# A change to a kernel

A Trainium2 kernel in raw Bass. Each change is traced through the code before it is run; then its result is given, and at the end why.

## The inputs

From the reference program:

~~~python
D_MODEL = 1024
BATCH = 1
SEQ = 1024
DEPTH = 2
DEC_BATCH = 1
DEC_SEQ = 32
PAST_LEN = 512
CHUNK = 64
Q_BLOCK = 128
D_HEAD = 64
H_A = (D_MODEL // 2) // D_HEAD
B_WIDTH = D_MODEL // 2
G_B = 4
B_CHUNK = 128
H_C = (D_MODEL // 2) // D_HEAD
KV_C = max(1, H_C // 4)
H_IDX = 4
D_IDX = 64
TOPK_MAX = 256
D_D = D_MODEL // 2
CONV_W = 3
D_FF = 4 * D_MODEL
N_EVEN = (DEPTH + 1) // 2
N_ODD = DEPTH // 2
EPS = 1e-6
NEG = -1e30
EVEN_SPLITS = (H_A * D_HEAD, H_A * D_HEAD, H_A * D_HEAD, B_WIDTH, B_WIDTH)
ODD_SPLITS = (H_C * D_HEAD, KV_C * D_HEAD, KV_C * D_HEAD, H_IDX * D_IDX, D_IDX, H_IDX, D_D, D_D, D_D)
EVEN_IN = sum(EVEN_SPLITS)
ODD_IN = sum(ODD_SPLITS)
MIX_OUT = H_A * D_HEAD + B_WIDTH
kernel_name = 'hybrid_streaming_encoder_step'
_drawn_inputs = setup_inputs
def setup_inputs(seed: int = 0) -> dict:
    key = jax.random.key(seed)
    ks = iter(jax.random.split(key, 32))
    def nrm(shape, scale=1.0):
        return jax.random.normal(next(ks), shape, jnp.float32) * scale
    def gain(shape):
        return 1.0 + 0.05 * nrm(shape)
    return {
        'x_prompt': nrm((BATCH, SEQ, D_MODEL)),
        'x_sample': nrm((DEC_BATCH, DEC_SEQ, D_MODEL)),
        'cache_a_k': nrm((N_EVEN, DEC_BATCH, PAST_LEN, H_A, D_HEAD)),
        'cache_a_v': nrm((N_EVEN, DEC_BATCH, PAST_LEN, H_A, D_HEAD)),
        'cache_c_k': nrm((N_ODD, DEC_BATCH, PAST_LEN, KV_C, D_HEAD)),
        'cache_c_v': nrm((N_ODD, DEC_BATCH, PAST_LEN, KV_C, D_HEAD)),
        'cache_c_kidx': nrm((N_ODD, DEC_BATCH, PAST_LEN, D_IDX)),
        'state_d_conv': nrm((N_ODD, DEC_BATCH, CONV_W - 1, D_D)),
        'norm_mix_g': gain((DEPTH, D_MODEL)),
        'norm_ffn_g': gain((DEPTH, D_MODEL)),
        'w_in_even': nrm((N_EVEN, D_MODEL, EVEN_IN), D_MODEL ** -0.5),
        'gq_a': gain((N_EVEN, D_HEAD)),
        'gk_a': gain((N_EVEN, D_HEAD)),
        'g_b': gain((N_EVEN, B_WIDTH)),
        'ws_b': nrm((N_EVEN, G_B, B_CHUNK, B_CHUNK), B_CHUNK ** -0.5),
        'bs_b': gain((N_EVEN, G_B, B_CHUNK)),
        'w_out_even': nrm((N_EVEN, MIX_OUT, D_MODEL), MIX_OUT ** -0.5),
        'w_in_odd': nrm((N_ODD, D_MODEL, ODD_IN), D_MODEL ** -0.5),
        'gq_c': gain((N_ODD, D_HEAD)),
        'gk_c': gain((N_ODD, D_HEAD)),
        'conv_w_d': nrm((N_ODD, CONV_W, D_D), CONV_W ** -0.5),
        'w_out_odd': nrm((N_ODD, MIX_OUT, D_MODEL), MIX_OUT ** -0.5),
        'w_ffn1': nrm((DEPTH, D_MODEL, D_FF), D_MODEL ** -0.5),
        'w_ffn2': nrm((DEPTH, D_FF, D_MODEL), D_FF ** -0.5),
    }
def setup_inputs(seed=0):
    import zlib
    import numpy as np
    out = dict(_drawn_inputs(seed))
    spreads = {}
    factors = {'gq_a': 4.208, 'gq_c': 8.0}
    for name, (base, spread) in spreads.items():
        noise = np.random.default_rng([zlib.crc32(name.encode()), seed]).standard_normal(out[name].shape)
        drawn = base * np.exp(spread * noise) if base else spread * noise
        out[name] = __import__('jax').numpy.asarray(drawn.astype(out[name].dtype))
    for name, factor in factors.items():
        out[name] = (out[name] * factor).astype(out[name].dtype)
    return out
~~~

## The kernel

This version passes the check below. Parts that the changes do not touch are left out, as marked.

~~~python
from contextlib import ExitStack
import concourse.bass as bass
from concourse import mybir
F32 = mybir.dt.float32
F32R = mybir.dt.float32r
BF16 = mybir.dt.bfloat16
I32 = mybir.dt.int32
ALU = mybir.AluOpType
ACT = mybir.ActivationFunctionType
P = 128
D = 1024
KT = D // P
TP, TS = 1024, 32
NT = TP + TS
NTT = 9
NCH, CH = 3, NT // 3
FF = 4096
PAST = 512
# ... lines 19 to 50 left out
SC_S = sum(P * (b + 1) for b in range(2, 8))
def tok(i):
    return i * P, (P if i < 8 else TS)
def build_encoder(nc, dram):
    ctx = ExitStack()
    with ctx:
        base = (nc.sbuf_base + 31) // 32 * 32
        def at(name, offset, shape, dtype=F32):
            return nc.alloc_sbuf_tensor_at(name, shape, dtype, offset=base + offset)
        def sem(name):
            return ctx.enter_context(nc.semaphore(name))
        ZB = NT * 4
        o_z = 0
        o_h = o_z + NZ * ZB
        o_w = o_h + 2 * KT * ZB
        o_e = o_w + 6 * UN * 4
        o_f = o_e + (SC_S + PAST + TS) * 4
        Z = at("Z", o_z, [P, NZ, NT])
        xT = at("xT", o_z, [P, KT, NT])
        hid = at("hid", o_h + 4 * ZB, [P, 2, 2, 2, NT], F32R)
        rbuf = at("rbuf", o_h + 12 * ZB, [P, 2, NT])
        hz = at("hz", o_z + KT * ZB, [P, 6, 2, NT], F32R)
        sqt = at("sqt", o_z + 20 * ZB, [P, NT])
        h = at("h", o_h, [P, KT, 2, NT], F32R)
        stage = at("stage", o_w, [P, 2, UN])
        w_sp = at("w_sp", o_w + 2 * UN * 4, [P, 2, 2, UN], F32R)
        xtok = at("xtok", o_h, [P, NTT, D])
        rstd = at("rstd", o_e, [P, NT])
        ident = at("ident", o_f, [P, P])
        ones = at("ones", o_f + 512, [P, P])
        spread = at("spread", o_f + 1024, [P, P])
        gv = at("gv", o_f + 1536, [P, 64])
        eps = at("eps", o_f + 1792, [P, 1])
        wi = at("wi", o_f + 1824, [P, NTT, 4])
# ... lines 85 to 90 stand in the diff
        vbs = at("vbs", o_e + 13952, [P, 512])
        r_q = Z[:, 20, :]
        r_k = at("r_k", o_e + 5760, [P, NT])
        ktok = at("ktok", o_z + 16 * ZB, [P, 8, 512])
        kts = at("kts", o_e + 9856, [P, 512])
        spread4e = at("spread4e", o_e + 9984, [P, 4, P])
        sg = [at(f"sg{i}", o, [P, 2, QC]) for i, o in enumerate([o_z + EV * ZB + 4096 * i for i in range(4)] + [o_h + 61440])]
        kept = [at(f"kept{i}", o_h + 18432 + 8224 * i, [P, 2, 2 * QC + 3]) for i in range(2)]
        stay = [at(f"stay{i}", o_h + 36864 + 4096 * i, [P, 2, QC]) for i in range(2)]
        wT = [at("wT0", o_z + 20 * ZB, [P, 2, QC]), at("wT1", o_e + 13952, [P, 2, QC])]
        ident_r, dneg_r = (at(n, o_e + 11904 + 512 * i, [P, P], F32R) for i, n in enumerate(("ident_r", "dneg_r")))
        kpt = at("kpt", o_h + 36864, [P, PT, 512])
        kpT = at("kpT", o_h + 45056, [P, 4, PAST])
        vpt = at("vpt", o_h + 53248, [P, PT, 512])
        dneg = at("dneg", o_e + 5248, [P, P])
        wsb = at("wsb", o_e + 5760, [P, 4, P])
        wsT = at("wsT", o_e + 7808, [P, 4, P])
        sgt = at("sgt", o_e + 16000, [P, 4, P])
        bsr = at("bsr", o_e + 9856, [1, 512])
        score = at("score", o_e, [P, SC_S + PAST + TS])
        PS = ctx.enter_context(nc.psum_tensor("PS", [P, 8, 512], F32))
        def psz(j):
            s = 3 * (j % 2)
            return PS[:, s:s + 3, 0:CH]
        def tri3(a):
            return a.rearrange("p (c n) -> p c n", c=NCH)
        spill = nc.dram_tensor("x_spill", [P, KT * NT], F32).ap()
        w_stage = [sem("w_stage0"), sem("w_stage1")]
        w_hi_done = sem("w_hi_done")
        w_split = sem("w_split")
# ... lines 121 to 172 left out
        def gemm_tile(pe, j, slot, nk, wcol, wstep, m, rhs, dj2=0, blk=None, between=None, at_k=5, ks=range(KT)):
# ... lines 174 to 176 left out
            for i, k in enumerate(ks[:nk]):
# ... lines 178 to 181 left out
                for n, (a, b) in enumerate(((0, 0), (0, 1), (1, 0))):
# ... lines 183 to 189 left out
        def gemm_in_unit(pe, u, j, widths=(P, P), du=0, dj2=0, blk=None, rhs=lambda k, b: h[:, k, b, :]):
            pe.wait_ge(w_split, u + 1 + du)
            for t, m in enumerate(widths):
                gemm_tile(pe, j + t, u % 2, KT, t * P, 256, m, rhs, dj2,
                          blk if t == 0 else None)
        def pe_ffn(pe, u0, j0, blkh, c0, times):
# ... lines 196 to 202 left out
            pe.matmul(PS[:, 6, 0:TS], ones[:, :], rstd[:, TP:NT], start=True, stop=True).then_inc(ss_done, 1)
# ... lines 204 to 218 left out
        def act_ffn(act, ch, j0, c0, times):
            for i, (b, c, n) in enumerate(((6, 0, 512), (7, 512, 512), (6, TP, TS))):
# ... lines 221 to 304 left out
        xss = at("xss", o_f + 1824, [P, 2, NTT])
# ... lines 306 to 332 left out
        def dve_x_diag(dve, ch):
            dve.wait_ge(xss_done, NTT + 1)
            ch.link(dve.reciprocal(xss[:, 0, :], xss[:, 1, :]))
            for i in range(NTT):
                dve.tensor_scalar(diag[:, i, :], ident[:, :], xss[:, 0, i:i + 1], None, ALU.mult).then_inc(xd_done, 1)
# ... lines 338 to 346 left out
        def act_n2(act):
# ... lines 348 to 359 left out
            for i, (b, c, n) in enumerate(((6, 0, 512), (7, 512, 512), (6, TP, TS))):
# ... lines 361 to 366 left out
        def dve_n2(dve):
# ... lines 368 to 399 left out
            for i, (a, b) in enumerate(((0, TP), (TP, NT))):
# ... lines 401 to 407 left out
        def pe_n2_tail(pe):
            pe.wait_ge(n2_root, 1)
            pe.matmul(PS[:, 6, 0:TS], ones[:, :], rstd[:, TP:NT], start=True, stop=True).then_inc(n2_sum, 1)
        def act_mix(act, b, slots, done, count, stored, bytes_):
            act.wait_ge(done, count)
            act.wait_ge(stored, bytes_)
            if b == 4:
                act.wait_ge(y_done, 28)
            for k, s in enumerate(slots):
                act.activation(h[:, k, 0, :], Z[:, s, :], ACT.Copy).then_inc(hi_done, 1)
            act.wait_ge(h_ready, 8 * b + 8)
            act.dma_start(xT[:, :, :].rearrange("p k n -> p (k n)"), spill).then_inc(x_back, 16)
        def dve_mix(dve, b, slots):
            for k, s in enumerate(slots):
# ... lines 422 to 438 left out
        def pe_sums(pe, tiles, j, q0):
            pe.wait_ge(set_free[j % 2], j // 2)
            for t, x in enumerate(tiles):
# ... lines 442 to 446 left out
        def dve_spread4(dve, ch, x):
            ch.link(dve.memset(x[:, :, :], 0.0))
            for t in range(4):
                r = slice(32 * t, 32 * t + 32)
# ... lines 451 to 482 left out
        def pe_turn(pe, bank, s, i):
            c0, m = tok(i)
            for t in range(4):
                mm = pe.transpose(PS[0:m, bank, t * P:(t + 1) * P], Z[:, s + t, c0:c0 + m], ident[:, :])
# ... lines 487 to 528 left out
        def pe_ws(pe):
            pe.wait_ge(ws_in, 32)
            pe.wait_ge(vb_read, NTT)
            for g in range(4):
                mm = pe.transpose(PS[:, 6, g * P:(g + 1) * P], wsb[:, g, :], ident[:, :])
# ... lines 534 to 701 left out
        def pe_stick(pe):
# ... lines 703 to 705 left out
            for t in range(4):
                for i in range(PT):
                    mm = pe.transpose(PS[:, 4 + t, i * P:(i + 1) * P], kpt[:, i, t * P:(t + 1) * P], ident[:, :])
# ... lines 709 to 727 left out
        def pe_z(pe, s):
            b, ps, k0, w = STEPS[s]
            z = zps(s)
            for n, p in enumerate(ps):
                for e in range(2):
                    r = slice(64 * e, 64 * e + 64)
# ... lines 734 to 741 left out
        def pe_sample_z(pe, s):
            own = newest(s)
            z = zps(s)
            for p in range(4):
                q = slice(TS * p, TS * p + TS)
                for e in range(2):
                    r = slice(64 * e, 64 * e + 64)
                    if own:
                        pe.matmul(z[q, e, 0:TS], Z[r, EQ + p, TP:NT], Z[r, EK + p, TP:NT],
                                  start=True, stop=True, skip_group_check=True)
                    else:
                        mm = pe.matmul(z[q, e, :], Z[r, EQ + p, TP:NT], kpT[r, p, :],
                                       start=True, stop=True, skip_group_check=True)
            if own:
                for p in range(4):
                    for e in range(2):
                        mm = pe.matmul(z[TS * p:TS * p + TS, e, 0:TS], dneg[0:TS, 0:TS], ident[0:TS, 0:TS],
                                       start=False, stop=True, skip_group_check=True)
            mm.then_inc(a_z, 1)
        def pe_w_turns(pe, s, e):
# ... lines 762 to 765 left out
            for c in range(0, n, P):
                m = min(P, n - c)
                mm = pe.transpose(PS[0:m, 4 + e, c:c + P], sg[s % 5][:, e, c:c + m], ident[:, :])
            mm.then_inc(a_tn[e], 1)
        def pe_w_v(pe, s):
# ... lines 771 to 775 left out
            for n, p in enumerate(ps):
# ... lines 777 to 797 left out
        def dve_stick(dve, ch):
            for x, y in ((ident_r, ident), (dneg_r, dneg)):
# ... lines 800 to 860 left out
        kpTc = r2("kpTc", 33792, [P, 2, PAST])
        vptc = r2("vptc", 37888, [P, PT, P])
        m01 = r2("m01", 44032, [P, 2, 256])
        sel = Z[:, 6:9, 0:D]
        cinp = r2("cinp", 46080, [P, 4, NT + 4])
        st = r2("st", 63040, [P, 4, 72])
        yc = at("yc", o_z + OC * ZB, [P, NT + 2])
        ytap = at("ytap", o_z + (OC + 2) * ZB, [P, NT + 2])
        zslot = lambda name, s, shape: at(name, o_z + s * ZB, shape)
        qi = zslot("qi", 15, [P, 2, NT])
        kiD = zslot("kiD", 13, [P, NT])
        kipt = zslot("kipt", 14, [P, PT, P])
        kipT = at("kipT", o_z + 14 * ZB + 2112, [P, PAST])
        kitok = zslot("kitok", 17, [P, NTT, HD])
        reach = at("reach", o_z + 6 * ZB, [P, SC_S + PAST + TS], BF16)
        pT = [at(f"pT{i}", o, [P, D]) for i, o in enumerate((o_z + 6 * ZB, o_z + 6 * ZB + 4096,
                                                             o_z + OH * ZB, o_z + OH * ZB + 4096))]
        kS = Z[:, 8, :]
        kip_in, kid_in, kid_cp = sem("kip_in"), sem("kid_in"), sem("kid_cp")
        i_tp, i_rd = sem("i_tp"), sem("i_rd")
        i_mm, i_relu, i_acc = sem("i_mm"), sem("i_relu"), sem("i_acc")
        ki_out, out_c = sem("ki_out"), sem("out_c")
        kptc = zslot("kptc", 7, [P, 2, PT, P])
        sel_done = sem("sel_done")
        spread5 = zslot("spread5", 9, [P, 5, P])
        O_SQ = [17, 18, 19, 20, 9]
        r_o = Z[:, 10, :]
        OT = [0, 1, 2, 3, 4, 5, 13, 14, 15, 16, 17, 18, 19, 20, 9, 10, 11, 12]
        OJ = [J_OIN + j for j in (0, 1, 2, 3, 4, 5, 6, 7, 8, 9, 11, 12, 13, 14, 20, 21, 22, 23)]
        cand_set, act_count = sem("cand_set"), sem("act_count")
# ... lines 891 to 896 stand in the diff
        NPAIR = 36
        BLOCKS = [0, 1, 2, 3, 4, 5, 6, 7, 8]
        ROWS = [P] * 6 + [TS]
        SC0 = [SCORE0[b] for b in range(2, 8)] + [SC_S]
        SCN = [P * (b + 1) for b in range(2, 8)] + [PAST + TS]
        ACT_BLOCKS, DVE_BLOCKS = (5, 4, 3), (2, 1, 6, 0)
        def banks(b, n, m):
            return PS[0:m, b:b + 2, :].rearrange("p b n -> p (b n)")[:, 0:n]
        def act_z_evac(act, j0, s0, n, func):
            Zf = Z[:, :, :].rearrange("p s n -> p (s n)")
            with act.Fori(0, n // 2) as i:
                for t in range(2):
                    act.wait_ge(job_done, j0 + t + 1 + i * 2)
                    dst = Zf[:, bass.ds(i * (2 * NT) + (s0 + t) * NT, NT)]
                    act.activation(tri3(dst), psz(j0 + t), func).then_inc(set_free[(j0 + t) % 2], 1)
        def pe_odd_sums(pe):
            pe.wait_ge(set_free[J_OS % 2], J_OS // 2)
            pe.wait_ge(n2_done, 3)
            for c in range(NCH):
                pe.matmul(psz(J_OS)[:, c, :], ones[0:1, :], Z[0:1, s_epsv, c * CH:(c + 1) * CH], start=True, stop=False)
            for t in range(5):
                pe.wait_ge(zsq, 13 + t)
                g = 32 * (t % 4)
                for c in range(NCH):
                    mm = pe.matmul(psz(J_OS)[g:g + 32, c, :], (heads5 if t == 4 else heads)[:, :],
                                   Z[:, O_SQ[t], c * CH:(c + 1) * CH], start=False, stop=(t > 0))
            mm.then_inc(job_done, 1)
        def pe_odd_spread(pe):
            pe.wait_ge(sp4, 2)
            pe.wait_ge(zr, 3)
# ... lines 927 to 932 left out
        def pe_scores(pe):
            for n2 in range(14):
# ... lines 935 to 938 left out
                if bi < 6:
                    b = bi + 2
                    for c in range(0, SCN[bi], 512):
                        w = min(512, SCN[bi] - c)
                        for e in range(2):
                            r = slice(64 * e, 64 * e + 64)
# ... lines 945 to 948 left out
                else:
                    for e in range(2):
                        r = slice(64 * e, 64 * e + 64)
                        pe.matmul(PS[0:TS, b0 + 2 * e, :], qi[r, t, TP:NT], kipT[r, :], start=True, stop=True)
                    for e in range(2):
                        r = slice(64 * e, 64 * e + 64)
                        pe.matmul(PS[0:TS, b0 + 2 * e + 1, 0:TS], qi[r, t, TP:NT], kiD[r, TP:NT],
                                  start=True, stop=True).then_inc(i_mm, 1)
        def pe_odd(pe):
# ... lines 958 to 963 left out
            for i in range(NTT):
                c0, m = tok(i)
                mm = pe.transpose(PS[0:m, 7 - i // 7, (i % 7) * 68:(i % 7 + 1) * 68], Z[0:68, OKI, c0:c0 + m],
                                  ident[0:68, 0:68])
            mm.then_inc(i_tp, 1)
            def kip_turns():
                pe.wait_ge(kip_in, 32)
                pe.wait_ge(i_rd, 6)
                for i in range(PT):
                    mm = pe.transpose(PS[:, 6, i * P:(i + 1) * P], kipt[:, i, :], ident[:, :])
                mm.then_inc(i_tp, 1)
            pe.wait_ge(w_split, U_OIN + 2)
            gemm_tile(pe, J_OI + 2, (U_OIN + 1) % 2, KT, 0, 256, P, hh, between=kip_turns)
            evacuated(pe, J_OI + 1)
            evacuated(pe, J_OI + 2)
            pe.wait_ge(kid_in, 16)
            pe.wait_ge(kid_cp, 1)
            pe.wait_ge(i_rd, 7)
            pe_scores(pe)
            pe.wait_ge(i_acc, 27)
            with pe.Fori(0, 2) as i:
                for s in range(2):
                    gemm_in_unit(pe, U_OIN + 2 + s, J_OIN + 2 * s, du=i * 2, dj2=i * 2)
            gemm_in_unit(pe, U_OIN + 6, J_OIN + 8)
            pe_odd_sums(pe)
            gemm_in_unit(pe, U_OIN + 7, J_OIN + 11)
            gemm_in_unit(pe, U_OIN + 8, J_OIN + 13)
            pe_odd_spread(pe)
            gemm_in_unit(pe, U_OIN + 9, J_OIN + 20)
            gemm_in_unit(pe, U_OIN + 10, J_OIN + 22)
            evacuated(pe, J_OOUT - 1)
            evacuated(pe, J_OOUT - 2)
            for n in range(6):
                s, b0 = (OV, 4) if n < 3 else (OK, -3)
                for t in range(3):
# ... lines 999 to 1014 stand in the diff
                    c0, m = tok(b)
                    if it >= 1:
                        pe.wait_ge(c_m, 2 * it)
                    if b < 8:
                        for c in range(0, (b + 1) * P, 512):
                            w = min(512, (b + 1) * P - c)
                            for e in range(2):
                                keys = Z[:, OK, :] if g == e else kS
                                r = slice(64 * e, 64 * e + 64)
                                mm = pe.matmul(PS[:, 2 * e + c // 512, 0:w], Z[r, OQ + p, c0:c0 + P], keys[r, c:c + w],
                                               start=True, stop=True)
                                if c + w == (b + 1) * P:
                                    mm.then_inc(c_l, 1)
                    else:
                        for e in range(2):
                            r = slice(64 * e, 64 * e + 64)
                            pe.matmul(PS[0:TS, 2 * e, :], Z[r, OQ + p, TP:NT], kpTc[r, 0 if g == e else 1, :],
                                      start=True, stop=True)
                        for e in range(2):
                            keys = Z[:, OK, :] if g == e else kS
                            r = slice(64 * e, 64 * e + 64)
                            pe.matmul(PS[0:TS, 2 * e + 1, 0:TS], Z[r, OQ + p, TP:NT], keys[r, TP:NT],
                                      start=True, stop=True).then_inc(c_l, 1)
                if 0 <= it - 2 < NPAIR:
                    pe_p_turns(pe, 2 * (it - 2))
                if 0 <= it - 3 < NPAIR:
                    pe_pv(pe, it - 3)
                if 0 <= it - 2 < NPAIR:
                    pe_p_turns(pe, 2 * (it - 2) + 1)
            pe.wait_ge(c_at, 9)
            pe_outproj(pe, U_OOUT, J_OOUT, 4)
        def pe_p_turns(pe, t):
# ... lines 1047 to 1050 left out
            if b < 8:
                for kt in range(b + 1):
                    mm = pe.transpose(PS[:, 4 + kt // 4, (kt % 4) * P:(kt % 4 + 1) * P],
                                      Lb[:, t % 6, kt * P:(kt + 1) * P], ident[:, :])
            else:
                for kt in range(5):
                    w = P if kt < 4 else TS
                    mm = pe.transpose(PS[0:w, 4, kt * TS:(kt + 1) * TS],
                                      Lb[0:TS, t % 6, kt * P:kt * P + w], ident[0:TS, 0:TS])
            mm.then_inc(c_t, 1)
        def pe_pv(pe, i):
# ... lines 1062 to 1065 left out
            if p == 0 and q >= 2:
                pe.wait_ge(c_at, q - 1)
# ... lines 1068 to 1082 left out
        def act_odd(act, ch):
# ... lines 1084 to 1092 left out
            def count(n):
                act.wait_ge(cand_set, n + 1)
                for bi in ACT_BLOCKS:
                    r = slice(SC0[bi], SC0[bi] + SCN[bi])
# ... lines 1097 to 1103 left out
                    count(n)
                    n += 1
                if t != 5:
                    j = OJ[t]
                    act.wait_ge(job_done, j + 1)
                    act.activation(tri3(Z[:, OT[t], :]), psz(j), ACT.Copy).then_inc(set_free[j % 2], 1)
                if t < 5:
                    evacuated(act, OJ[t])
                    act.activation(Z[:, O_SQ[t], :], Z[:, OQ + t, :], ACT.Square).then_inc(zsq, 1)
            act.wait_ge(job_done, J_OS + 1)
            act.activation(tri3(r_o), psz(J_OS), ACT.Sqrt).then_inc(set_free[J_OS % 2], 1)
            for n in range(3):
                i = n * 3
                act.wait_ge(c_tp, 4 + n)
                if n < 2:
                    act.activation(ktc[:, i:i + 3, :], PS[:, n, 0:3 * P].rearrange("p (i d) -> p i d", i=3), ACT.Copy).then_inc(c_rd[1], 1)
                else:
                    act.activation(ktc[:, 6:8, :], PS[:, n, 0:2 * P].rearrange("p (i d) -> p i d", i=2), ACT.Copy).then_inc(c_rd[1], 1)
                    act.activation(ktc[0:TS, 8, :], PS[0:TS, n, 2 * P:3 * P], ACT.Copy).then_inc(c_rd[1], 1)
            for n in range(2):
                act.wait_ge(c_tp, 7 + n)
                act.activation(kpTc[:, n, :], PS[:, 7 - 4 * n, :], ACT.Copy).then_inc(c_rd[1], 1)
            for it in range(NPAIR + 2):
                if it >= 2:
                    pt_out(act, 2 * (it - 2))
                if it < NPAIR:
                    m, n = (P, (BLOCKS[it // 4] + 1) * P) if it < 32 else (TS, PAST + TS)
                    for e in range(2):
                        t = 2 * it + e
                        x = Lb[0:m, t % 6, 0:n]
# ... lines 1134 to 1140 stand in the diff
            eng.wait_ge(c_t, t + 1)
            if t >= 4:
                eng.wait_ge(c_pv, t // 2 - 1)
            pieces = ((x[:, 0:(b + 1) * P], banks(4, (b + 1) * P, P)),) if b < 8 else \
                     ((x[0:TS, P:P + TS], PS[0:TS, 4, P:P + TS]), (x[:, 0:P], PS[:, 4, 0:P]))
            for dst, src in pieces:
                ins = eng.activation(dst, src, ACT.Copy) if e == 0 else eng.tensor_copy(dst, src)
            ins.then_inc(c_pt[e], 1)
        def dve_odd(dve, ch):
            def out(j, dst, r, m=P):
                dve.wait_ge(job_done, j + 1)
                dve.tensor_tensor(tri3(dst), psz(j)[0:m], tri3(Z[0:m, r, :]), ALU.mult).then_inc(set_free[j % 2], 1)
            dve.wait_ge(n2_done, 3)
            out(J_OI, Z[0:68, OKI, :], s_r, 68)
            out(J_OI + 1, qi[:, 1, :], s_r)
            dve.wait_ge(i_tp, 1)
            for i0, n, m, b in ((0, 7, P, 7), (7, 1, P, 6), (8, 1, TS, 6)):
                c = (i0 % 7) * 68
                src = PS[0:m, b, c:c + n * 68].rearrange("p (i d) -> p i d", d=68)
                dve.tensor_copy(kitok[0:m, i0:i0 + n, :], src[:, :, 0:HD]).then_inc(i_rd, 1)
                dve.tensor_scalar(wi[0:m, i0:i0 + n, :], src[:, :, HD:68], SC_UP * 4 ** -0.5, None, ALU.mult).then_inc(i_rd, 1)
            dve.wait_ge(i_tp, 2)
            dve.tensor_copy(kipT[:, :], PS[:, 6, :]).then_inc(i_rd, 1)
            out(J_OI + 2, qi[:, 0, :], s_r)
            dve.wait_ge(i_rd, 7)
            for n in range(28):
                bi, hh = n // 4, n % 4
                m = ROWS[bi]
                tile = bi + 2 if bi < 6 else 8
                s = score[0:m, SC0[bi]:SC0[bi] + SCN[bi]]
# ... lines 1171 to 1194 left out
            for n in range(32):
# ... lines 1196 to 1199 left out
                for bi in DVE_BLOCKS:
                    r, m = slice(SC0[bi], SC0[bi] + SCN[bi]), ROWS[bi]
# ... lines 1202 to 1239 left out
            for bi in range(7):
                r, m = slice(SC0[bi], SC0[bi] + SCN[bi]), ROWS[bi]
# ... lines 1242 to 1252 left out
            for t in range(4):
                r = slice(32 * t, 32 * t + 32)
# ... lines 1255 to 1267 left out
                ch.mark(dve.tensor_scalar(room, room, k - n + 0.5, BIG, ALU.add, ALU.mult))
                ch.link(dve.tensor_scalar(eq, s, thr, BIG, ALU.is_equal, ALU.mult))
                ch.link(dve.tensor_tensor_scan(rank, eq, eq, 0.0, ALU.add, ALU.max))
                ch.link(dve.scalar_tensor_tensor(eq, rank, room, eq, ALU.is_le, ALU.mult))
                ins = dve.scalar_tensor_tensor(s, le, -BIG, eq, ALU.mult, ALU.add)
                if bi < 6:
                    ch.link(ins)
                else:
                    ins.then_inc(sel_done, 1)
            select(0)
            select(1)
            out(OJ[12], Z[:, OT[12], :], s_r2)
            select(2)
            out(OJ[13], Z[:, OT[13], :], s_r2)
            dve_scale(dve, OQ, G_QC, J_OR, 4)
            dve_scale(dve, OK, G_KC, J_OR + 4, 1)
            select(3)
            select(4)
            out(OJ[14], Z[:, OT[14], :], s_r)
            select(5)
            out(OJ[15], Z[:, OT[15], :], s_r)
            select(6)
            out(OJ[16], Z[:, OT[16], :], s_r)
            out(OJ[17], Z[:, OT[17], :], s_r)
            dve.wait_ge(sel_done, 1)
            for n in range(3):
                i = n * 3
                dve.wait_ge(c_tp, n + 1)
                if n < 2:
                    dve.tensor_copy(vtc[:, i:i + 3, :], PS[:, 4 + n, 0:3 * P].rearrange("p (i d) -> p i d", i=3)).then_inc(c_rd[0], 1)
# ... lines 1298 to 1303 stand in the diff
            ch.mark(dve.memset(m01[0:64, 1, 192:256], NEG))
            ch.sync()
            for it in range(NPAIR + 4):
                if 1 <= it <= NPAIR:
                    i = it - 1
                    m = P if i < 32 else TS
                    dve.wait_ge(c_e, 2 * i + 2)
                    dve.reciprocal(st[0:m, 2, 2 * i:2 * i + 2], st[0:m, 1, 2 * i:2 * i + 2]).then_inc(c_r, 1)
                if it < NPAIR:
                    b = BLOCKS[it // 4]
                    m, n = (P, (b + 1) * P) if b < 8 else (TS, PAST + TS)
                    mask = m01[:, b, 0:n] if b < 2 else score[0:m, SC0[b - 2]:SC0[b - 2] + n]
                    for e in range(2):
                        t = 2 * it + e
                        dve.wait_ge(c_l, t + 1)
                        if t >= 6:
                            dve.wait_ge(c_t, t - 5)
                        dve.tensor_tensor_reduce(Lb[0:m, t % 6, 0:n], banks(2 * e, n, m), mask, -HD ** -0.5, 3e38,
                                                 ALU.add, ALU.min, st[0:m, 0, t:t + 1]).then_inc(c_m, 1)
                if it == 0:
                    dve.tensor_tensor(cinp[:, :, TP + 4:TP + 4 + TS], Z[:, OC:OC + 4, TP:NT], Z[:, OH:OH + 4, TP:NT],
                                      ALU.mult).then_inc(cv_done, 1)
                if 1 <= it < 5:
                    dve.tensor_tensor(cinp[:, it - 1, 2:2 + TP], Z[:, OC + it - 1, 0:TP], Z[:, OH + it - 1, 0:TP],
# ... lines 1328 to 1333 stand in the diff
                    dve.wait_ge(c_pv, 4 * q + 4)
                    dve.tensor_copy(Z[:, OQ:OQ + 4, c0:c0 + m],
                                    PS[:, 6 + q % 2, :].rearrange("p (k q) -> p k q", k=4)[:, :, 0:m]).then_inc(c_at, 1)
            dve_mix(dve, 4, [0, 1, 2, 3, 9, 10, 11, 12])
            dve_pre_ffn(dve, 3, J_OOUT)
        def pool_odd(pool):
            def conv(n):
                k, n = n // 7, n % 7
                if n or k:
                    pool.wait_ge(y_done, 7 * k + n)
                w = gv[:, G_CW + 4 * ((n + 1) // 2) + k:G_CW + 4 * ((n + 1) // 2) + k + 1] if n < 5 else None
                if n == 0:
                    ins = pool.tensor_scalar(yc[:, :], cinp[:, k, 0:NT + 2], w, 1.0, ALU.mult, ALU.mult)
                elif n in (1, 3):
                    j = (n + 1) // 2
                    ins = pool.tensor_scalar(ytap[:, :], cinp[:, k, j:j + NT + 2], w, 1.0, ALU.mult, ALU.mult)
                elif n in (2, 4):
                    ins = pool.tensor_tensor(yc[:, :], yc[:, :], ytap[:, :], ALU.add)
                else:
                    z0, z1, y0 = (0, TP, 0) if n == 5 else (TP, NT, TP + 2)
                    z = Z[:, OB + k, z0:z1]
                    ins = pool.tensor_tensor(z, z, yc[:, y0:y0 + z1 - z0], ALU.mult)
                ins.then_inc(y_done, 1)
            for i in range(NPAIR):
                m, n = (P, (BLOCKS[i // 4] + 1) * P) if i < 32 else (TS, PAST + TS)
                pool.wait_ge(c_r, i + 1)
                for t in (2 * i, 2 * i + 1):
# ... lines 1361 to 1368 stand in the diff
                    if n == 5:
                        conv(7 * k + 6)
        def sp_odd(sp_, weights):
            w = cols(dram["w_in_odd"][0])
            def unit(n):
                c, width = ODD_UNITS[n]
                weights(U_OIN + n, w[:, :, c:c + width], width)
            unit(0)
            unit(1)
            ki = dram["cache_c_kidx"][0, 0].rearrange("(i p) d -> p i d", p=P)
            sp_.wait_ge(n2_sum, 2)
            for e in range(2):
                sp_.dma_start(kipt[:, :, 64 * e:64 * e + 64], ki).then_inc(kip_in, 16)
            evacuated(sp_, J_OI)
            sp_.dma_start(kiD[64:128, :], Z[0:64, OKI, :]).then_inc(kid_in, 16)
            unit(2)
            unit(3)
            sp_.wait_ge(i_rd, 7)
            sp_.dma_start(dram["new_c_kidx_prompt"][0, 0].rearrange("(i p) d -> p i d", p=P),
                          kitok[:, 0:8, :]).then_inc(ki_out, 16)
            sp_.dma_start(dram["new_c_kidx_sample"][0, 0], kitok[0:TS, 8, :]).then_inc(ki_out, 16)
            for n in range(4, 11):
                unit(n)
            for n in range(2):
                weights(U_OOUT + n, cols(dram["w_out_odd"][0])[:, :, n * 256:(n + 1) * 256])
            sp_.wait_ge(sel_done, 1)
            evacuated(sp_, J_OR + 4)
            sp_.dma_start(kS[64:128, :], Z[0:64, OK, :]).then_inc(ks_in, 16)
            sp_.dma_start(kS[0:64, :], Z[64:128, OK, :]).then_inc(ks_in, 16)
            kc = dram["cache_c_k"][0, 0].rearrange("(i p) g d -> g p i d", p=P)
            for n in range(2):
                for g in range(2):
                    e = g if n == 0 else 1 - g
# ... lines 1402 to 1410 stand in the diff
                sp_.dma_start(dram[name + "_prompt"][0, 0].rearrange("(i p) g d -> p i (g d)", p=P),
# ... lines 1412 to 1422 stand in the diff
        y_tp = sem("y_tp")
        y_rd = [sem("y_dve"), sem("y_act")]
        out_k, out_v = sem("out_k"), sem("out_v")
        block = ctx.enter_context(nc.Block())
        cols = lambda w: w.rearrange("(k p) n -> p k n", p=P)
        rows = lambda w: w.rearrange("(r p) n -> p r n", p=P)
        stage_in = [stage[:, s, :].rearrange("p (k n) -> p k n", k=KT) for s in range(2)]
        stage_dn = [stage[:, s, :].rearrange("p (k n) -> p k n", k=2) for s in range(2)]
        CONSTS = 3
        @block.sync
        def _(sp_):
            xp = dram["x_prompt"][0].rearrange("(i p) d -> i p d", p=P)
            for i in range(NTT):
                src = xp[i] if i < 8 else dram["x_sample"][0]
                sp_.dma_start(xtok[0:tok(i)[1], i, :], src).then_inc(x_in[i], 16)
            loads = [(gv[:, G_FFN:G_FFN + 16], dram["norm_ffn_g"].rearrange("l (k p) -> p (l k)", p=P)),
                     (gv[:, G_VB:G_VB + 4], dram["g_b"].rearrange("a (k p) -> p (a k)", p=P)),
                     (gv[:, G_CW:G_CW + 12], dram["conv_w_d"][0].rearrange("j (k p) -> p (j k)", p=P))]
            for c, name in ((G_QA, "gq_a"), (G_KA, "gk_a"), (G_QC, "gq_c"), (G_KC, "gk_c")):
                for e in range(2):
# ... lines 1443 to 1448 stand in the diff
                    sp_.wait_ge(w_split, u - 1 + du)
                dst = stage_in[s][:, :, 0:width] if src.shape[1] == KT else stage_dn[s]
                sp_.dma_start(dst, src).then_inc(w_stage[s], 16)
            def gate_weights():
                sp_.dma_start(wsb[:, :, :], dram["ws_b"][0].rearrange("g p q -> p g q")).then_inc(ws_in, 16)
                sp_.dma_start(bsr[:, :], dram["bs_b"].rearrange("a g p -> a (g p)")).then_inc(ws_in, 16)
            def ffn_units(u0, w1, w2):
                weights(u0, w1[:, :, 0:256])
                with sp_.Fori(0, NCHUNK - 1) as c:
                    weights(u0 + 1, w1[:, :, bass.ds(c * 256 + 256, 256)], du=c * 2)
                    weights(u0 + 2, w2[:, bass.ds(c * 2, 2), :], du=c * 2)
                weights(u0 + 31, w2[:, 30:32, :])
            for n, c in enumerate(E_COLS[1:], 1):
                weights(U_EIN + n, cols(dram["w_in_even"][0])[:, :, c:c + 256])
                if n == 1:
                    gate_weights()
            weights(U_EOUT, cols(dram["w_out_even"][0])[:, :, 0:256])
            weights(U_EOUT + 1, cols(dram["w_out_even"][0])[:, :, 256:512])
            sp_.wait_ge(vb_read, NTT)
            sp_.dma_start(dram["new_b_v_sample"][0, 0], vbs[0:TS, :]).then_inc(out_vb, 16)
            sp_.wait_ge(job_done, J_EIN + 27)
            sp_.dma_start(kpt[:, :, :], dram["cache_a_k"][0, 0].rearrange("(i p) h d -> p i (h d)", p=P)).then_inc(b_in, 16)
            sp_.dma_start(vpt[:, :, :], dram["cache_a_v"][0, 0].rearrange("(i p) h d -> p i (h d)", p=P)).then_inc(b_in, 16)
            sp_.wait_ge(v_read, NTT)
            sp_.wait_ge(turn_rd[0], 5)
            sp_.wait_ge(turn_rd[1], 4)
            for name, x in (("new_a_v", vtok), ("new_a_k", ktok)):
                so = out_k if x is ktok else out_v
                sp_.dma_start(dram[name + "_prompt"][0, 0].rearrange("(i p) h d -> p i (h d)", p=P),
                              x[:, 0:8, :]).then_inc(so, 16)
                sp_.dma_start(dram[name + "_sample"][0, 0].rearrange("t h d -> t (h d)"),
                              kts[0:TS, :] if x is ktok else x[0:TS, 8, :]).then_inc(so, 16)
            weights(U_EOUT + 2, cols(dram["w_out_even"][0])[:, :, 512:768])
            weights(U_EOUT + 3, cols(dram["w_out_even"][0])[:, :, 768:1024])
            ffn_units(U_F0, cols(dram["w_ffn1"][0]), rows(dram["w_ffn2"][0]))
            sp_odd(sp_, weights)
            ffn_units(U_F1, cols(dram["w_ffn1"][1]), rows(dram["w_ffn2"][1]))
            yp = dram["y_prompt"][0].rearrange("(i p) d -> i p d", p=P)
            for i in range(NTT):
                sp_.wait_ge(y_rd[i % 2], i // 2 + 1)
                out_start(sp_, yp[i] if i < 8 else dram["y_sample"][0], xtok[0:tok(i)[1], i, :])
            sp_.wait_ge(out_k, 32)
# ... lines 1491 to 1497 stand in the diff
            pool.memset(ident[:, :], 0.0).then_inc(pool_step, 1)
            pool.memset(ones[:, :], 1.0).then_inc(pool_step, 1)
            pool.memset(dneg[:, :], NEG).then_inc(pool_step, 1)
            pool.memset(eps[:, :], EPS).then_inc(consts, 1)
            pool.wait_ge(pool_step, 3)
            pool.affine_select(out=ident[:, :], in_=ident[:, :], compare_op=ALU.not_equal, fill=1.0, base=0,
                               pattern=[[-1, P]], channel_multiplier=1).then_inc(consts, 1)
            pool.affine_select(out=dneg[:, :], in_=dneg[:, :], compare_op=ALU.is_ge, fill=0.0, base=0,
                               pattern=[[-1, P]], channel_multiplier=1).then_inc(consts, 1)
            def last_job(u):
                if u < U_EOUT:
                    return J_EIN + E_UNITS[u] + 1
                for u0, j0, n in ((U_EOUT, J_EOUT, 4), (U_OOUT, J_OOUT, 4)):
                    if u0 <= u < u0 + n:
                        return j0 + 2 * (u - u0) + 1
                if U_OIN <= u < U_OOUT:
                    n = u - U_OIN
                    return J_OI + 2 * n + (1 if n in (0, 7, 8) else 6 if n > 8 else 0)
                u0, j0 = (U_F0, J_F0) if u < U_OIN else (U_F1, J_F1)
                n = u - u0
                if n == 0:
                    return j0 + 1
                if n == 31:
                    return j0 + 159
                return j0 + 2 + 10 * ((n - 1) // 2) + (1 if n % 2 else 9)
            def split(u, du=0, ds=0, dj=0):
                s = u % 2
                pool.wait_ge(w_stage[s], 16 * (u // 2 + 1) + ds)
                if u >= 2:
# ... lines 1527 to 1559 left out
        def _(act):
            ch = Chain(act, act_step)
            act.dma_start(gv[:, G_MIX:G_MIX + 16], dram["norm_mix_g"].rearrange("l (k p) -> p (l k)", p=P),
                          allow_slow_non_contiguous=True).then_inc(vmix, 16)
# ... lines 1564 to 1572 left out
            act_mix(act, 1, [0, 1, 2, 3, 12, 13, 14, 15], att_a, 1, out_v, 32)
# ... lines 1574 to 1623 left out
        def _(pe):
            pe.wait_ge(consts, CONSTS)
            for i in range(NTT):
# ... lines 1627 to 1630 left out
                for k in range(KT):
                    mm = pe.transpose(PS[:, 2 * (i % 4) + k // 4, (k % 4) * P:(k % 4) * P + m],
                                      xtok[0:m, i, k * P:(k + 1) * P], ident[0:m, 0:m])
# ... lines 1634 to 1646 left out
            for i in range(NTT):
# ... lines 1648 to 1650 left out
                for k in range(KT):
                    mm = pe.transpose(PS[0:m, 2 * (i % 4) + k // 4, (k % 4) * P:(k % 4 + 1) * P],
                                      xT[:, k, c0:c0 + m], ident[:, :])
                mm.then_inc(y_tp, 1)
_INS = ["x_prompt", "x_sample", "cache_a_k", "cache_a_v", "cache_c_k", "cache_c_v", "cache_c_kidx", "state_d_conv",
        "norm_mix_g", "norm_ffn_g", "w_in_even", "gq_a", "gk_a", "g_b", "ws_b", "bs_b", "w_out_even",
        "w_in_odd", "gq_c", "gk_c", "conv_w_d", "w_out_odd", "w_ffn1", "w_ffn2"]
_OUTS = [("y_prompt", (1, TP, D)), ("y_sample", (1, TS, D)),
         ("new_a_k_prompt", (1, 1, TP, NH, HD)), ("new_a_v_prompt", (1, 1, TP, NH, HD)),
         ("new_a_k_sample", (1, 1, TS, NH, HD)), ("new_a_v_sample", (1, 1, TS, NH, HD)),
         ("new_b_v_sample", (1, 1, TS, 512)),
         ("new_c_k_prompt", (1, 1, TP, 2, HD)), ("new_c_v_prompt", (1, 1, TP, 2, HD)),
         ("new_c_kidx_prompt", (1, 1, TP, HD)),
# ... lines 1664 to 1672 left out
    arrays, dram = {}, {}
# ... lines 1674 to 1676 left out
        dram[name] = nc.dram_tensor(f"in_{name}", a.shape, _mybir.dt.from_np(a.dtype), kind="ExternalInput").ap()
    for name, shape in _OUTS:
        dram[name] = nc.dram_tensor(f"out_{name}", shape, _mybir.dt.float32, kind="ExternalOutput").ap()
# ... lines 1680 to 1682 left out
~~~

## The check

Each version is built for the chip and then run in the instruction-level simulator with its race detector on. The run must end, and the outputs must be finite and agree with the reference within bounds. A version can fail by a data race, a semaphore race, a deadlock, NaN or inf, wrong values, a read of memory that it has not written, or a refusal by the build. The simulator fills memory that was never written with NaN and refuses most reads of bytes that still belong to an earlier tile.

## Change 1, to the kernel above

~~~diff
--- before.py
+++ after.py
@@ -85,6 +85,7 @@
         bs_ = at("bs_", o_f + 1984, [P, 8, 8])
         heads = at("heads", o_f + 2304, [P, 32])
         heads5 = at("heads5", o_f + 2432, [P, 32])
+        crow = at("crow", o_f + 2560, [36, 2, P])
         G_MIX, G_FFN, G_QA, G_KA, G_VB, G_QC, G_KC, G_CW = 0, 16, 32, 33, 34, 38, 39, 40
         vtok = at("vtok", o_h, [P, NTT, 512])
         vbtok = at("vbtok", o_z + EV * ZB, [P, 8, 512])
@@ -891,6 +892,7 @@
         c_tp, c_rd = sem("c_tp"), [sem("c_rd_dve"), sem("c_rd_act")]
         ks_in, cp_in, vp_in, cst_in = sem("ks_in"), sem("cp_in"), sem("vp_in"), sem("cst_in")
         cv_done, y_done = sem("cv_done"), sem("y_done")
+        cv_tp, cv_rd = sem("cv_tp"), sem("cv_rd")
         c_l, c_m, c_e, c_t, c_pv = (sem(x) for x in ("c_logits", "c_max", "c_exp", "c_turned", "c_pv"))
         c_pt = [sem("c_pt_act"), sem("c_pt_dve")]
         c_r, c_n, c_at = sem("c_recip"), sem("c_norm"), sem("c_at")
@@ -999,16 +1001,26 @@
                     i = (n % 3) * 3 + t
                     c0, m = tok(i)
                     mm = pe.transpose(PS[0:m, b0 + n, t * P:(t + 1) * P], Z[:, s, c0:c0 + m], ident[:, :])
+                if n == 2:
+                    pe.wait_ge(cst_in, 16)
+                    for j in range(2):
+                        mm = pe.transpose(PS[:, 6, 3 * P + 4 * j:3 * P + 4 * j + 4], crow[0:4, j, :], ident[0:4, 0:4])
                 mm.then_inc(c_tp, 1)
             pe.wait_ge(cp_in, 64)
             for n in range(2):
                 for i in range(PT):
                     mm = pe.transpose(PS[:, 7 - 4 * n, i * P:(i + 1) * P], kptc[:, n, i, :], ident[:, :])
                 mm.then_inc(c_tp, 1)
-            pe.wait_ge(c_rd[0], 4)
+            pe.wait_ge(c_rd[0], 5)
             pe.wait_ge(c_rd[1], 6)
             pe.wait_ge(ks_in, 32)
             for it in range(NPAIR + 3):
+                if it == 8:
+                    pe.wait_ge(cv_done, 6)
+                    for n, c in enumerate((NT + 2, TP)):
+                        for j in range(2):
+                            mm = pe.transpose(PS[0:4, 1, (2 * n + j) * P:(2 * n + j + 1) * P], cinp[:, :, c + j], ident[:, :])
+                        mm.then_inc(cv_tp, 1)
                 if it < NPAIR:
                     b, p = BLOCKS[it // 4], it % 4
                     g = p // 2
@@ -1134,7 +1146,7 @@
                         act.wait_ge(c_m, t + 1)
                         act.activation(x, x, ACT.Exp, scale=-1.0, bias=st[0:m, 0, t:t + 1],
                                        accum_out=st[0:m, 1, t:t + 1]).then_inc(c_e, 1)
-            act_mix(act, 4, [0, 1, 2, 3, 9, 10, 11, 12], c_at, 9, out_c, 128)
+            act_mix(act, 4, [0, 1, 2, 3, 9, 10, 11, 12], c_at, 9, out_c, 64)
         def pt_out(eng, t):
             b, e = BLOCKS[t // 8], t % 2
             x = pT[t % 4]
@@ -1298,6 +1310,8 @@
                 else:
                     dve.tensor_copy(vtc[:, 6:8, :], PS[:, 4 + n, 0:2 * P].rearrange("p (i d) -> p i d", i=2)).then_inc(c_rd[0], 1)
                     dve.tensor_copy(vtc[0:TS, 8, :], PS[0:TS, 4 + n, 2 * P:3 * P]).then_inc(c_rd[0], 1)
+                    dve.tensor_copy(cinp[:, :, TP + 2:TP + 4].rearrange("p k j -> p j k"),
+                                    PS[:, 6, 3 * P:3 * P + 8].rearrange("p (j k) -> p j k", j=2)).then_inc(c_rd[0], 1)
             dve.memset(cinp[:, :, 0:2], 0.0).then_inc(cv_done, 1)
             ch.link(dve.memset(m01[:, :, :], 0.0))
             ch.mark(dve.memset(m01[0:64, 0, 64:128], NEG))
@@ -1328,6 +1342,11 @@
                                       ALU.mult).then_inc(cv_done, 1)
                 if 2 <= it < NPAIR + 2:
                     pt_out(dve, 2 * (it - 2) + 1)
+                if it == 9:
+                    for n in range(2):
+                        dve.wait_ge(cv_tp, n + 1)
+                        r = slice(32 * n, 32 * n + 4)
+                        dve.tensor_copy(crow[r, :, :], PS[0:4, 1, 2 * n * P:2 * (n + 1) * P].rearrange("p (j n) -> p j n", j=2)).then_inc(cv_rd, 1)
                 if it >= 7 and it % 4 == 3:
                     q = it // 4 - 1
                     c0, m = tok(BLOCKS[q])
@@ -1361,8 +1380,8 @@
                     x = Lb[0:m, t % 6, 0:n]
                     pool.tensor_scalar(x, x, st[0:m, 2, t:t + 1], 1.0, ALU.mult, ALU.mult).then_inc(c_n, 1)
                 if i == 8:
-                    pool.wait_ge(cst_in, 32)
                     pool.wait_ge(cv_done, 6)
+                    pool.wait_ge(c_rd[0], 5)
                 if 8 <= i < 32:
                     k, n = (i - 8) // 6, (i - 8) % 6
                     conv(7 * k + n)
@@ -1402,9 +1421,6 @@
                     sp_.dma_start(kptc[:, n, :, 64 * e:64 * e + 64], kc[g]).then_inc(cp_in, 16)
             sp_.wait_ge(job_done, J_OOUT)
             sp_.dma_start(vptc[:, :, :], dram["cache_c_v"][0, 0].rearrange("(i p) g d -> p i (g d)", p=P)).then_inc(vp_in, 16)
-            for j in range(2):
-                sp_.dma_start(cinp[:, :, TP + 2 + j], dram["state_d_conv"][0, 0, j].rearrange("(k p) -> p k", p=P),
-                              allow_slow_non_contiguous=True).then_inc(cst_in, 16)
             sp_.wait_ge(c_rd[0], 4)
             sp_.wait_ge(c_rd[1], 4)
             for name, x in (("new_c_v", vtc), ("new_c_k", ktc)):
@@ -1412,11 +1428,10 @@
                               x[:, 0:8, :]).then_inc(out_c, 16)
                 sp_.dma_start(dram[name + "_sample"][0, 0].rearrange("t g d -> t (g d)"),
                               x[0:TS, 8, :]).then_inc(out_c, 16)
-            sp_.wait_ge(cv_done, 6)
-            for name, c in (("prompt", TP), ("sample", NT + 2)):
-                for j in range(2):
-                    sp_.dma_start(dram["new_d_conv_" + name][0, 0, j].rearrange("(k p) -> p k", p=P),
-                                  cinp[:, :, c + j], allow_slow_non_contiguous=True).then_inc(out_c, 16)
+            sp_.wait_ge(cv_rd, 2)
+            for n, name in enumerate(("sample", "prompt")):
+                sp_.dma_start(dram["new_d_conv_" + name][0, 0].rearrange("j (k p) -> k j p", p=P),
+                              crow[32 * n:32 * n + 4, :, :]).then_inc(out_c, 16)
             for n in range(2, 4):
                 weights(U_OOUT + n, cols(dram["w_out_odd"][0])[:, :, n * 256:(n + 1) * 256])
         out_vb = sem("out_vb")
@@ -1443,6 +1458,7 @@
                     loads.append((gv[64 * e:64 * e + 64, c:c + 1], dram[name].rearrange("a d -> d a")))
             for dst, src in loads:
                 sp_.dma_start(dst, src, allow_slow_non_contiguous=True).then_inc(vecs, 16)
+            sp_.dma_start(crow[0:4, :, :], dram["state_d_conv"][0, 0].rearrange("j (k p) -> k j p", p=P)).then_inc(cst_in, 16)
             def weights(u, src, width=256, du=0):
                 s = u % 2
                 if u >= 2:
@@ -1491,7 +1507,7 @@
             sp_.wait_ge(out_v, 32)
             sp_.wait_ge(out_vb, 16)
             sp_.wait_ge(ki_out, 32)
-            sp_.wait_ge(out_c, 128)
+            sp_.wait_ge(out_c, 96)
             sp_.wait_ge(out_dma, 16 * outs[0])
         @block.gpsimd
         def _(pool):
~~~

### Trace

1. The diff, in order.
- `crow`, [36, 2, 128] fp32, at `o_f + 2560`, 1024 bytes per partition.
- New semaphores `cv_tp`, `cv_rd`.
- PE: two transposes of `crow[0:4]` into bank 6, columns 384 to 391, behind `cst_in` 16; `c_rd[0]` wait 4 to 5; at `it == 8` four transposes of `cinp` into bank 1.
- ACT: `act_mix(... out_c, 64)` in place of 128.
- DVE: copy of bank 6 into `cinp[:, :, TP+2:TP+4]`; at `it == 9` two copies of bank 1 into `crow`.
- Pool: `cst_in` wait replaced by `c_rd[0]` 5.
- SP: two state loads into `cinp` removed; four conv stores replaced by two from `crow`; one early load of `crow`; last wait 128 to 96.

2. Does `crow` fit and stay apart? `heads5` ends at 2432 + 128 = 2560, where `crow` starts; it ends at 3584. `ZB` = 4224. `UN` is 8 * 256 = 2048 from the `stage_in` view. If `NZ` is 21 (slot 20 is the highest printed), `o_w` = 37 * 4224 = 156288, `o_e` = 205440, `SC_S` = 4224, `o_f` = 205440 + 4768 * 4 = 224512. The end moves from 227072 to 228096, plus `base`, against 229376. `NZ`, `nc.sbuf_base` and possible hidden neighbours such as `diag` are not printed, so the total is not certain; no printed buffer overlaps the new kilobyte.

3. Initial state. The load puts `state[j, 128k+p]` at `crow[k, j, p]`, last dimension contiguous on both sides. The transposes give PS[p, 6, 384 + 4j + k]. For `n == 2`, `b0 + n` = 6 and t = 0..2 fills columns 0 to 383, so the eight columns are free. The DVE copy reads (j, k) and writes `cinp[:, k, TP+2+j]` through the permuted view. The layout matches the removed loads. `cst_in` now has one DMA, so 16 is complete.

4. Who orders that copy? `mm` is the last `crow` transpose, and its completion takes `c_tp` to 3; DVE waits `c_tp` 3. The increments of `c_rd[0]` are 1 + 1 + 3 = 5, all on DVE. PE waits 5 before bank 6 is reused for PV. Pool waits 5 before `conv(0)` reads `cinp`. SP's `c_rd[0]` 4 covers both halves of `vtc`, since the fifth increment belongs to the `cinp` copy. The copy comes after all odd input GEMMs in PE order, the same point from which DVE writes `cinp[:, :, 0:2]`. This closes.

5. The `cinp` transposes. `cv_done` gets 1 (memset), 1 at `it == 0` and 4 at `it` 1..4, so 6. DVE reaches `it` 4 using logits that PE issued by its own `it` 4, so PE waiting at 8 makes no cycle. Columns NT+2, NT+3 are the last two sample values (sample starts at TP+4), and TP, TP+1 the last two of the prompt. The outputs are [4, 128], filling bank 1 columns 0..511 in two halves.

6. Is bank 1 free? ACT's earlier read of it is covered by `c_rd[1]` 6. At `it` 8 the block is b = 2 with 384 keys, using banks 0 and 2. Bank 1 is next written at b = 4, `it` 16, after PE waits `c_m` 32, which DVE gives at its `it` 15, beyond its copies at 9.

7. Can DVE read the first half while PE writes the second half in the same bank and quadrant? `cv_tp` 1 alone would permit it, and the Trainium skill's PSUM page makes any two-engine access of one bank and quadrant a collision, disjoint columns included. But DVE at `it` 9 first executes `dve.wait_ge(c_l, t + 1)` with t = 19, so `c_l` 20. Those matmuls follow all four transposes, and matmuls complete in program order. The line `dve.wait_ge(c_l, t + 1)` closes it.

8. The copies to `crow[0:4]` and `crow[32:36]` start at partitions 0 and 32. Overwriting `crow[0:4]` is after the PE read, by `c_tp` 3. Names match: n = 0 is sample in PE, in the DVE slices and in SP's enumerate. SP waits `cv_rd` 2 before both stores. Nothing later overwrites `crow`.

9. Now `out_c`. SP issues four stores for `new_c_v` and `new_c_k` (16 each, 64), then `sp_.wait_ge(cv_rd, 2)`, then two conv stores (16 each). The total is 96. SP's final `wait_ge(out_c, 96)` needs all six. ACT's `act.wait_ge(stored, bytes_)` is with 64. Does 64 mean the first four?

10. Between the fourth store and the fifth SP waits only on `cv_rd`, incremented by DVE at `it` 9. Neither PE's transposes nor DVE's copies wait on `out_c`. So all six stores may be in flight on one semaphore. Values from the conv stores can fill the count: for example 16 + 16 from conv plus 32 from k/v gives 64 with half of the k/v stores outstanding. The Trainium skill's DMA page says completion is not FIFO per issuing engine, and that a wait can pass early when two DMAs in flight share a semaphore.

11. Is ACT ordered before the conv stores, making 64 exact? ACT first waits `c_at` 9, whose last increment comes from the DVE loop near its end, long after `it` 9. So the conv stores can be issued before ACT's wait. `y_done` 28 and `h_ready` say nothing about the stores. The earlier 128 was the complete total of eight stores, so it did not have this ambiguity.

12. What does the wait protect? `act.activation(h[:, k, 0, :], ...)` overwrites `h`; the addresses of `vtc` and `ktc` are in lines left out, so the overlap cannot be added up. The conv stores read `crow`, outside `h`, which explains the lowered number. The wait can be satisfied by different increments whatever that overlap is.

13. Remaining: the SP order `cv_rd` then weights for `U_OOUT + 2` does not block PE before its output projection. No deadlock appears.

14. Ranking: the partial wait on `out_c` at 64, with two unordered stores adding to the same semaphore, is the one fault the printed lines establish. It is a property of the ordering, even where the k/v stores would finish first in time. Space is the lesser doubt. The forecast is a semaphore race on `out_c`.

Verdict before the run: it fails with a semaphore race (chance of passing: 14 in 100).

### Result

The version failed with a semaphore race.

~~~text
SemaphoreRace: Activation (I-2379) waits for semaphore $188 out_c >= 64, which can be met by SP (I-264) (incremented it to 16), SP (I-265) (incremented it to 32), SP (I-266) (incremented it to 48), SP (I-267) (incremented it to 64) and also by SP (I-266) (incremented it to 48), SP (I-267) (incremented it to 64), SP (I-269) (incremented it to 80), SP (I-270) (incremented it to 96): on hardware the wait may pass after either.
~~~

## Trying a fix

Steps 10 and 11 found it: Activation's wait for 64 on `out_c` should mean the k/v stores I-264 to I-267, but I-266 and I-267 plus conv stores I-269 and I-270 also supply 64. Waiting for all six, 96, removes the alternative without another semaphore.

~~~diff
--- before.py
+++ after.py
@@ -1147,5 +1147,5 @@
                         act.activation(x, x, ACT.Exp, scale=-1.0, bias=st[0:m, 0, t:t + 1],
                                        accum_out=st[0:m, 1, t:t + 1]).then_inc(c_e, 1)
-            act_mix(act, 4, [0, 1, 2, 3, 9, 10, 11, 12], c_at, 9, out_c, 64)
+            act_mix(act, 4, [0, 1, 2, 3, 9, 10, 11, 12], c_at, 9, out_c, 96)
         def pt_out(eng, t):
             b, e = BLOCKS[t // 8], t % 2
~~~

Six stores of 16 make 96, so no subset can meet Activation's wait, and SP's final wait already asks for the same total. No deadlock follows: the conv stores need only `cv_rd` 2, given at DVE's iteration 9, before `c_at` reaches 9. Buffers and DMAs stay unchanged. The remaining risk is a second fault hidden by the first message, such as an overlap of `crow` with a buffer in left-out lines. Chance of passing: 88 in 100.

The patched version passed the check.

The run confirms that 96 on `out_c` removes the race and that the check finds no second fault; the patched version was not run on a chip. The patch adds more order than needed: ACT now also waits for the conv stores, which read `crow`, outside `h`. The forecast's "need only `cv_rd` 2" is false: earlier SP waits, such as `sp_.wait_ge(c_rd[1], 4)`, come first.

## Why change 1 failed

The rule that decides: an increment that a wait does not count is safe if it is ordered after the wait, or after the increments that the wait counted. The conv stores' increments are ordered after neither. By the Trainium skill's DMA page, two DMAs in flight on one semaphore can together meet a count before the earlier one has landed. Before the change, ACT waited for 128, the full total of eight stores. On a chip the wait at 64 could pass early by the same page. Whether ACT's writes to `h` then damage bytes still being stored depends on the addresses of `vtc` and `ktc`, which are left out; not run.

The trace in hindsight. The forecast of the trace was right, and steps 9 to 11 decided it. The mix in step 10, 32 from the conv stores plus 32 from the others, is the mix the message prints. Step 2 rested on an assumed `NZ` of 21 and an unprinted `nc.sbuf_base`; the patched version keeps `crow`, so the build accepts the space. Steps 3 to 8, on the transposes, bank 1 and the `crow` partitions, name no fault, and the patched version keeps all that code. Step 12 left the overlap of `vtc` and `ktc` with `h` open, and the result does not settle it.

To carry over. When a wait asks for less than the total that its semaphore receives, check that every increment it does not count is ordered after the wait, or after the increments that it counts. Otherwise give the uncounted group its own semaphore, or wait for the full total.
